# A change to a kernel

A Trainium2 kernel in Tile. Each change is traced through the code before it is run; then its result is given, and at the end why.

## The inputs

From the reference program:

~~~python
D_MODEL = 1024
BATCH = 1
SEQ = 1024
DEPTH = 2
N_MIXERS = 4
DN_ALPHA = (2.0 * DEPTH) ** 0.25
DN_BETA = (8.0 * DEPTH) ** -0.25
LN_EPS = 1e-5
GDN_HEADS = 8
GDN_DK = D_MODEL // GDN_HEADS
GDN_DV = D_MODEL // GDN_HEADS
GDN_CONV = 4
GDN_CHUNK = 64
RET_HEADS = 4
RET_DK = D_MODEL // RET_HEADS
RET_DV = 2 * D_MODEL // RET_HEADS
RET_CHUNK = 128
RET_ROPE_BASE = 10000.0
GMLP_CHUNK = 128
GMLP_WIDTH = 2 * D_MODEL
GMLP_GROUPS = 8
SB_HEADS = 16
SB_DH = D_MODEL // SB_HEADS
SB_BLOCK = 128
FFN_HIDDEN = ((8 * D_MODEL // 3 + 255) // 256) * 256
FFN_CONV = 3
kernel_name = 'hybrid_interleaved_gdn_ret_gmlp_sb_trunk'
F32 = jnp.float32
_drawn_inputs = setup_inputs
def setup_inputs(seed: int = 0) -> dict:
    key = jax.random.key(seed)
    ks = jax.random.split(key, 32)
    D, F = D_MODEL, FFN_HIDDEN
    def nrm(i, shape, scale):
        return jax.random.normal(ks[i], shape, F32) * scale
    gdn_qkv = 2 * GDN_HEADS * GDN_DK + GDN_HEADS * GDN_DV
    gdn_in = gdn_qkv + GDN_HEADS * GDN_DV + 2 * GDN_HEADS
    ret_in = 2 * RET_HEADS * RET_DK + 2 * RET_HEADS * RET_DV
    a_vals = jax.random.uniform(ks[14], (GDN_HEADS,), F32, 1.0, 16.0)
    dt = jnp.exp(jax.random.uniform(ks[15], (GDN_HEADS,), F32, math.log(1e-3), math.log(1e-1)))
    return {
        'x': nrm(0, (BATCH, SEQ, D), 1.0),
        'c': nrm(1, (BATCH, D), 1.0),
        'cond_w': nrm(2, (D, D), D ** -0.5),
        'cond_b': nrm(3, (D,), 0.01),
        'ada_w': nrm(4, (DEPTH, D, 6 * D), 0.1 * D ** -0.5),
        'ada_b': nrm(5, (DEPTH, 6 * D), 0.01),
        'ln_g': 1.0 + nrm(6, (DEPTH, 2, D), 0.02),
        'ln_b': nrm(7, (DEPTH, 2, D), 0.02),
        'ffn_up': nrm(8, (DEPTH, D, 2 * F), D ** -0.5),
        'ffn_conv_w': nrm(9, (DEPTH, FFN_CONV, F), FFN_CONV ** -0.5),
        'ffn_conv_b': nrm(10, (DEPTH, F), 0.01),
        'ffn_down': nrm(11, (DEPTH, F, D), DN_BETA * F ** -0.5),
        'gdn_w_in': nrm(12, (D, gdn_in), D ** -0.5),
        'gdn_conv_w': nrm(13, (GDN_CONV, gdn_qkv), GDN_CONV ** -0.5),
        'gdn_a_log': jnp.log(a_vals),
        'gdn_dt_bias': dt + jnp.log(-jnp.expm1(-dt)),
        'gdn_norm_w': 1.0 + nrm(16, (GDN_DV,), 0.02),
        'gdn_w_out': nrm(17, (GDN_HEADS * GDN_DV, D), DN_BETA * (GDN_HEADS * GDN_DV) ** -0.5),
        'ret_w_in': nrm(18, (D, ret_in), D ** -0.5),
        'ret_w_out': nrm(19, (RET_HEADS * RET_DV, D), DN_BETA * (RET_HEADS * RET_DV) ** -0.5),
        'gmlp_w_in': nrm(20, (D, 2 * GMLP_WIDTH), D ** -0.5),
        'gmlp_ln_g': 1.0 + nrm(21, (GMLP_WIDTH,), 0.02),
        'gmlp_ln_b': nrm(22, (GMLP_WIDTH,), 0.02),
        'gmlp_w_s': nrm(23, (GMLP_GROUPS, GMLP_CHUNK, GMLP_CHUNK), GMLP_CHUNK ** -0.5),
        'gmlp_b_s': 1.0 + nrm(24, (GMLP_GROUPS, GMLP_CHUNK), 0.01),
        'gmlp_w_out': nrm(25, (GMLP_WIDTH, D), DN_BETA * GMLP_WIDTH ** -0.5),
        'sb_w_in': nrm(26, (D, 3 * D), D ** -0.5),
        'sb_w_out': nrm(27, (D, D), DN_BETA * D ** -0.5),
    }
def setup_inputs(seed=0):
    import zlib
    import numpy as np
    out = dict(_drawn_inputs(seed))
    spreads = {}
    factors = {'cond_b': 32.393, 'ada_b': 4.77, 'ffn_conv_b': 8.0, 'gdn_norm_w': 22.961}
    for name, (base, spread) in spreads.items():
        noise = np.random.default_rng([zlib.crc32(name.encode()), seed]).standard_normal(out[name].shape)
        drawn = base * np.exp(spread * noise) if base else spread * noise
        out[name] = __import__('jax').numpy.asarray(drawn.astype(out[name].dtype))
    for name, factor in factors.items():
        out[name] = (out[name] * factor).astype(out[name].dtype)
    return out
~~~

## The kernel

This version passes the check below. Parts that the changes do not touch are left out, as marked.

~~~python
import math
from contextlib import ExitStack, nullcontext
import numpy as np
import concourse.bass as bass
from concourse import mybir
from concourse._compat import with_exitstack
F32 = mybir.dt.float32
F32R = mybir.dt.float32r
AF = mybir.ActivationFunctionType
ALU = mybir.AluOpType
AX = mybir.AxisListType
P = 128
D = 1024
S = 1024
KT = D // P
HALF = 512
NCH = S // P
GH = 8
RH = 4
F = 2816
NF = F // P
HP = 3000
ABLK = ("11", "12", "22", "S1", "S2", "S3", "S4")
ALPHA = 4.0 ** 0.25
BAL = {"r11": 0, "r12": 0, "r22": 0, "rS1": 0, "rS2": 0, "rS3": 0, "rS4": 0, "rw21": 0, "rwT1": 0, "rwT2": 0, "rwT3": 0, "rwT4": 0, "rn": 0, "rh": 1, "011": 0, "012": 0, "022": 0, "0S1": 0, "0S2": 0, "0S3": 0, "0S4": 0, "0w21": 0, "0wT1": 0, "0wT2": 0, "0wT3": 0, "0wT4": 0, "0n": 1, "0h": 0, "f11": 0, "f12": 0, "f22": 0, "fS1": 0, "fS2": 0, "fS3": 0, "fS4": 0, "fw21": 0, "fwT1": 0, "fwT2": 0, "fwT3": 0, "fwT4": 0, "fn": 1, "fh": 0, "gw": 99, "gh": 0, "gn": 3, "b1": 0, "b2": 0, "b3": 0, "b4": 0, "bT": 0, "ba": 0, "rw11": 0, "rw22": 0, "0w11": 0, "0w22": 0, "fw11": 0, "fw22": 0}
LN_EPS = 1e-5
@with_exitstack
def trunk_kernel(ctx: ExitStack, tc, A):
    nc = tc.nc
    pe, act, dve, pool, sp = nc.tensor, nc.scalar, nc.vector, nc.gpsimd, nc.sync
    cp = ctx.enter_context(tc.tile_pool(name="cp", bufs=1))
    sb = ctx.enter_context(tc.tile_pool(name="sb", bufs=1))
    ps = ctx.enter_context(tc.tile_pool(name="ps", bufs=4, space=bass.MemoryType.PSUM))
    dr = ctx.enter_context(tc.tile_pool(name="dr", bufs=1, space=bass.MemoryType.DRAM))
    BUFS = {"hTa": 8, "hTb": 8, "qkv": 20, "aux": 4, "auh": 8, "lane": 4, "cv": 4, "ada": 1,
            "wr": 2, "wh": 2, "wl": 2, "t2": 3, "sm": 14, "sm2": 6, "st": 8, "s8": 6, "S": 6, "qx": 3, "fs": 1, "xT": 2}
    def tl(tag, shape, dt=F32, name=None):
        return sb.tile(shape, dt, tag=tag, name=name or tag, bufs=BUFS[tag])
    def two(tag, dt=F32, name=None):
        if tag in ("qkv", "auh"):
            return tl(tag, [P, HALF], dt, name), tl(tag, [P, HALF], dt, name)
        t = tl(tag, [P, 2, HALF], dt, name)
        return t[:, 0], t[:, 1]
    def ct(name, shape, dt=F32):
        return cp.tile(shape, dt, tag=name, name=name)
    def acc_tile():
        return ps.tile([P, HALF], F32, tag="acc", name="acc", bufs=4)
    def mm_tile():
        return ps.tile([P, HALF], F32, tag="mm", name="mm", bufs=2)
    def sc_tile():
        return ps.tile([P, HALF], F32, tag="sc", name="sc", bufs=2)
    def acc4():
        return [acc_tile(), acc_tile(), acc_tile(), acc_tile()]
    def bc(ap, n):
        return ap.unsqueeze(2).to_broadcast([ap.shape[0], ap.shape[1], n])
    def bm(ap, n):
        return ap.unsqueeze(1).to_broadcast([ap.shape[0], n, ap.shape[1]])
    def v4(ap):
        return ap.rearrange("p (c f) -> p c f", f=P)
    def flat(ap):
        return ap.rearrange("p a b -> p (a b)")
    def hs(half):
        return slice(half * HALF, (half + 1) * HALF)
    xs = [dr.tile([S, D], F32, tag=f"xs{i}", name=f"xs{i}") for i in range(3)]
    oTd = [dr.tile([GH, P, S], F32, tag="oTd0", name="oTd0")]
    def split(dst_h, dst_l, src, eng=dve):
        anchor["sp"] = act.activation(dst_h, src, AF.Copy)
        eng.tensor_tensor(dst_l, src, dst_h, ALU.subtract)
    anchor = {}
    def after(key):
        return tc.issue_after(anchor[key].ins) if key in anchor else nullcontext()
    def kn(ap):
        return ap.rearrange("p (k n) -> p k n", n=P)
    def load_w(src, tags=("wh", "wl"), raw="wr", eng=dve):
        wr = tl(raw, [P, D])
        anchor["w"] = sp.dma_start(wr, src)
        wh = tl(tags[0], [P, D], F32R, name="wh")
        wl = tl(tags[1], [P, D], F32R, name="wl")
        split(wh, wl, wr, eng)
        return kn(wh), kn(wl)
    def mm3(acc, w, k, hl, first, last, mm=pe.matmul):
        wh, wl = w
        mm(acc, wl[:, k], hl[0], start=first, stop=False)
        mm(acc, wh[:, k], hl[1], start=False, stop=False)
        mm(acc, wh[:, k], hl[0], start=False, stop=last)
    bg, pend = [], []
    bg_ps = [None]
    bg_tag = ["wr"]
    def bg_step(tile=mm_tile):
        bg_ps[0] = tile
        for p in pend:
            p[0] -= 1
        while pend and (pend[0][0] <= 0 or not bg):
            pend.pop(0)[1]()
            if not bg:
                break
        if bg:
            nxt = bg.pop(0)()
            if nxt:
                pend.append(list(nxt))
    rowq, rowp = [], []
    def row_step():
        if rowp:
            rowp.pop()()
        if rowq:
            nxt = rowq.pop(0)()
            if nxt:
                rowp.append(nxt[1])
    def gemm_feat(src, hT_, step=True):
        w = load_w(src)
        accs = [acc_tile() for _ in hT_]
        for a, ht in zip(accs, hT_):
            for k in range(KT):
                mm3(a, w, k, ht[k], k == 0, k == KT - 1)
        if step:
            bg_step(acc_tile)
        return accs
    cT = ct("cT", [P, KT])
    sp.dma_start(cT, A["cT"])
    dtb = ct("dtb", [P, GH])
    sp.dma_start(dtb, A["gdn_dt_bias"].to_broadcast([P, GH]))
    nea = ct("nea", [P, GH])
    sp.dma_start(nea, A["gdn_a_log"].to_broadcast([P, GH]))
    act.activation(nea, nea, AF.Exp)
    dve.tensor_scalar(nea, nea, -1.0, None, ALU.mult)
    ones = ct("ones", [P, P])
    pool.memset(ones, 1.0)
    mhalf = ct("mhalf", [P, NCH])
    pool.memset(mhalf, -0.5)
    phalf = ct("phalf", [P, NCH])
    pool.memset(phalf, 0.5)
    def col_sum(a, n, tile):
        pt = tile()
        for j in range(n):
            pe.matmul(pt[:, j:j + 1], a[:, j * P:(j + 1) * P], ones[:, 0:1], start=True, stop=True)
        return pt
    def by_cols(banks, w, v, k):
        for j, bank in enumerate(banks):
            pe.matmul(bank[:, 0:1], w[:, j * P:(j + 1) * P], v[:, k:k + 1], start=(k == 0), stop=(k == KT - 1))
    NV = 5
    a0 = tl("wr", [P, NV * P], name="mva")
    cbank = [acc_tile() for _ in range(KT - NV)]
    for k in range(KT):
        w = tl("hTa", [P, D], name="mvw")
        for hf in range(2):
            sp.dma_start(w[:, hs(hf)], A["cond_w"][k * P:(k + 1) * P, hs(hf)])
        wv = w[:, 0:NV * P]
        if k == 0:
            dve.tensor_scalar(a0, wv, cT[:, 0:1], None, ALU.mult)
        else:
            dve.scalar_tensor_tensor(a0, wv, cT[:, k:k + 1], a0, ALU.mult, ALU.add)
        by_cols(cbank, w[:, NV * P:], cT, k)
    vc = ct("vc", [P, VC["n"]])
    sp.dma_start(vc, A["vcols"])
    cst = ct("cst", [P, 3 * P])
    sp.dma_start(cst, A["cst"])
    ident, m_incl, m_low = [cst[:, i * P:(i + 1) * P] for i in range(3)]
    def vcol(name):
        a, n = VC[name]
        return vc[:, a:a + n]
    pt = col_sum(a0, NV, mm_tile)
    e = ct("e", [P, KT])
    for j, bank in enumerate(cbank):
        dve.tensor_add(e[:, NV + j:NV + 1 + j], bank[:, 0:1], vcol("cond_b")[:, NV + j:NV + 1 + j])
    dve.tensor_add(e[:, 0:NV], pt[:, 0:NV], vcol("cond_b")[:, 0:NV])
    act.activation(e, e, AF.Silu)
# ... lines 167 to 169 left out
    def bias_cols(i, j):
        return ada_b[:, i * 48 + j * 8:i * 48 + j * 8 + 8]
    def row_load(src, key=None, eng=sp, tag="auh"):
        t = two(tag, F32, "rowb")
        with after(key):
            for hf in range(2):
                eng.dma_start(t[hf], src[:, hs(hf)].to_broadcast([P, HALF]))
        return t
    def bg_ada(i, j, kind):
        box = {}
        def unit(nh, kp):
            wr = tl(bg_tag[0], [P, 2, HALF], name="mvw")
            c0 = j * D + nh * HALF
            sp.dma_start(wr, A["ada_w"][i, kp * 256:(kp + 1) * 256, c0:c0 + HALF].rearrange("(a p) n -> p a n", p=P))
            return 2 if bg_tag[0] == "xT" else 1, lambda: work(nh, kp, wr)
        def work(nh, kp, wr):
            if kp == 0:
                box["a"] = tl("ada", [P, HALF])
            a = box["a"]
            for kk in range(2):
                k = kp * 2 + kk
                if k == 0:
                    dve.tensor_scalar(a, wr[:, 0], e[:, 0:1], None, ALU.mult)
                else:
                    dve.scalar_tensor_tensor(a, wr[:, kk], e[:, k:k + 1], a, ALU.mult, ALU.add)
            if kp < KT // 2 - 1:
                return
            if kind == "col":
                if nh == 0:
                    vecs[i, j] = ct(f"v{i}{j}", [P, KT])
                gs = slice(4 * nh, 4 * nh + 4)
                v, b = vecs[i, j][:, gs], bias_cols(i, j)[:, gs]
                tp, pt = bg_ps[0](), tl("sm2", [P, 4], name="cs")
                for g in range(4):
                    pe.transpose(tp[:, g * P:(g + 1) * P], a[:, g * P:(g + 1) * P], ident)
                for g in range(4):
                    act.activation(a[:, g * P:(g + 1) * P], tp[:, g * P:(g + 1) * P], AF.Copy, accum_out=pt[:, g:g + 1])
# ... lines 207 to 210 left out
            else:
# ... lines 212 to 214 left out
                pt = bg_ps[0]()
                pe.matmul(pt, ones, a, start=True, stop=True)
                dve.scalar_tensor_tensor(g, pt, 1.0, g, ALU.add, ALU.add)
        for nh in range(2):
            for kp in range(KT // 2):
                bg.append(lambda nh=nh, kp=kp: unit(nh, kp))
    def fold(i, which, ln_idx):
        sh, sc = vecs[i, 3 * which], vecs[i, 1 + 3 * which]
        g = ln_gc[:, ln_idx * 8:ln_idx * 8 + 8]
        b = ln_bc[:, ln_idx * 8:ln_idx * 8 + 8]
        scale = ct(f"fs{i}{which}", [P, KT])
        shift = ct(f"fh{i}{which}", [P, KT])
        dve.tensor_mul(scale, sc, g)
        dve.tensor_mul(shift, sc, b)
        dve.tensor_add(shift, shift, sh)
        return scale, shift
    def build_one(tag, xts, scale, shift, f, eng=dve):
        pt = mm_tile()
        for t in range(4):
            pe.transpose(pt[:, t * P:(t + 1) * P], xts[t][:, f * P:(f + 1) * P], ident)
        tmp = tl("t2", [P, HALF])
        act.activation(tmp, pt, AF.Identity, bias=shift[:, f:f + 1], scale=scale[:, f:f + 1])
        ht = two(tag, F32R, "hT")
        split(ht[0], ht[1], tmp, eng)
        return ht
    def build_hT(tag, xts, scale, shift, fr=range(KT)):
        return [build_one(tag, xts, scale, shift, f) for f in fr]
    def load_row(src, half, t, key=None, tag="lane"):
        xt = tl(tag, [P, D], name="xt")
        r0 = half * HALF + t * P
        with after(key), after("w" if key is None else None):
            sp.dma_start(xt, src[r0:r0 + P, :])
        return xt
    def mma(acc, t, a, w, first, last, mm):
        sl = slice(t * P, (t + 1) * P)
        mm(acc, a[1][:, sl], w[0], start=first, stop=False)
        mm(acc, a[0][:, sl], w[1], start=False, stop=False)
        mm(acc, a[0][:, sl], w[0], start=False, stop=last)
    def normalize(xt, mv, on_act):
        if on_act:
            dve.scalar_tensor_tensor(mv[:, 2:3], mv[:, 0:1], -1.0, mv[:, 3:4], ALU.mult, ALU.mult)
            act.activation(xt, xt, AF.Identity, bias=mv[:, 2:3], scale=mv[:, 3:4])
        else:
            dve.tensor_scalar(xt, xt, mv[:, 0:1], mv[:, 3:4], ALU.subtract, ALU.mult)
    def proj_ln(half, nk, get_hl, wsrc, xsrc, G, key=None, final=None, hooks=(), per=2, tag="lane", done=None, then=()):
# ... lines 260 to 266 left out
        stats = [tl("st", [P, 2, 6]) for _ in range(4)]
        def mmt(acc, t, hl, w, kk, first, last):
            sl = slice(t * P, (t + 1) * P)
            wh, wl = w
            ns = slice(kk * 4, kk * 4 + 4)
            pe.matmul(acc, hl[1][:, sl], wh[:, ns], start=first, stop=False)
            pe.matmul(acc, hl[0][:, sl], wl[:, ns], start=False, stop=False)
            pe.matmul(acc, hl[0][:, sl], wh[:, ns], start=False, stop=last)
# ... lines 275 to 327 left out
    def ln_store(half, t, xts, dst, key):
        r0 = half * HALF + t * P
        anchor[key] = act.dma_start(dst[r0:r0 + P, :], xts[t])
    def gain_rows(n, key, tag="auh"):
        return [row_load(A[nm][n:n + 1, :], key, sp, tag) for nm in ("ln_g", "ln_b")]
    xg = [dr.tile([S, D], F32, tag=f"xg{i}", name=f"xg{i}") for i in range(3)]
    def bg_gain(n, src, dst, tag="lane"):
        gb = []
        def unit(c, r):
            if r == 0:
                gb[:] = [tl("auh", [P, HALF], name="gb") for _ in range(2)]
                with after("wi") if tag == "xT" else nullcontext():
                    for t, nm in zip(gb, ("ln_g", "ln_b")):
                        sp.dma_start(t, A[nm][n:n + 1, hs(c)].to_broadcast([P, HALF]))
            x = tl(tag, [P, HALF], name="xg")
            rs = slice(r * P, r * P + P)
            with after("wi") if tag == "xT" else nullcontext():
                sp.dma_start(x, src[rs, hs(c)])
            if r == 7:
                return gain(x, rs, c)
            return 1, lambda: gain(x, rs, c)
        def gain(x, rs, c):
            pool.tensor_tensor(x, x, gb[0], ALU.mult)
            pool.tensor_tensor(x, x, gb[1], ALU.add)
            (sp if tag == "lane" else pool).dma_start(dst[rs, hs(c)], x)
# ... lines 353 to 355 left out
    def ln_hooks(half, xts, tag, vecs2, out, dst, key, npool=0):
        def build(f):
            out.append(build_one(tag, xts, *vecs2(), f, pool if f < npool else dve))
        return ([lambda f=f: build(f) for f in range(KT)]
                + [lambda t=t: ln_store(half, t, xts, dst, key) for t in range(4)])
    def build_T(B, xts, scale, shift, tags):
# ... lines 362 to 365 left out
        def put(nm, k, src, eng=dve):
            t = two(tags[nm], F32R, nm)
            split(t[0], t[1], src, eng)
            B[nm][k] = t
        def load(f, tag):
            pt = mm_tile()
            for t in range(4):
                pe.transpose(pt[:, t * P:(t + 1) * P], xts[t][:, f * P:(f + 1) * P], ident)
            tmp = tl(tag, [P, HALF], name="bt")
            act.activation(tmp, pt, AF.Identity, bias=shift[:, f:f + 1], scale=scale[:, f:f + 1])
            return tmp
# ... lines 377 to 382 left out
        one = tl("S", [P, P], F32R, name="one")
        act.activation(one, ident, AF.Copy)
        def whole(b, k):
            pt = mm_tile()
            for i, x in enumerate(B[b][k]):
                pe.matmul(pt, one, x, start=(i == 0), stop=(i == 1))
            return pt
        def rest():
            for k in range(4):
                t1, b22 = raw[k]
                x11 = whole("11", k)
                dve.tensor_sub(b22, b22, t1)
                put("T3", k, b22, pool if BAL["b3"] & 1 << k else dve)
                dve.tensor_add(b22, b22, x11)
                put("T2", k, b22, pool if BAL["bT"] & 1 << k else dve)
                dve.tensor_sub(t1, t1, x11)
                put("T1", k, t1, pool if BAL["b1"] & 1 << k else dve)
                dve.tensor_sub(b22, whole("21", k), b22)
                put("T4", k, b22)
# ... lines 402 to 414 left out
        act.activation(oh, acc, AF.Copy, scale=w[:, 3:4])
# ... lines 416 to 421 left out
    def ssq_tile(ti, tr):
        o = feats[ti]
        r = ssq[ti] = ct(f"ssq{ti}", [P, NCH])
        for half in range(2):
# ... lines 426 to 430 left out
            for c in range(4):
                n = half * 4 + c
                cs = slice(c * P, (c + 1) * P)
                act.activation(sq[:, cs], pt[:, cs], AF.Square, accum_out=r[:, n:n + 1])
        if ti < GH:
            dve.tensor_scalar(r, r, 1e-6, 1e-6 * P, ALU.add, ALU.mult)
        else:
            dve.tensor_scalar(r, r, 1e-6, None, ALU.add)
    sc1 = ct("v01", [P, KT])
    sh1 = ct("v00", [P, KT])
    hT = [[], []]
    first = [None, GH, GH + 1, 0]
    ws = []
    accs = [None, None]
    mw = {}
    raw1 = []
    AB = 4 * GH
    def load_first(n):
        ti = first[n]
        raw1.append(tl("hTa", [P, KT * AB if ti is None else D], name="wr"))
        sp.dma_start(raw1[n], A["gdn_wab"] if ti is None else A["gdn_wqkv"][ti])
    def split_first(n):
        if first[n] is None:
            w = tl("wh", [P, KT * AB], F32R, name="wab")
            act.activation(w, raw1[n], AF.Copy)
            wv, rv = [t.rearrange("p (k n) -> p k n", n=AB) for t in (w, raw1[n])]
            dve.tensor_tensor(wv[:, :, AB // 2:], rv[:, :, AB // 2:], wv[:, :, AB // 2:], ALU.subtract)
            ws.append(wv)
            return
        tags = ("wh", "wl") if n == 1 else ("aux", "aux")
        w = [tl(tags[0], [P, D], F32R, name="wh"), tl(tags[1], [P, D], F32R, name="wl")]
        split(w[0], w[1], raw1[n])
        ws.append((kn(w[0]), kn(w[1])))
    def mod_loads(g):
        w = mw[g] = [tl("hTb" if g < 2 else "qkv", [P, HALF] if g > 1 else [P, 2, HALF], name="mvw") for _ in range(4 if g < 2 else 8)]
        for j, t in enumerate(w):
            sp.dma_start(t, A["ada0"][g][:, 2 * j:2 * j + 2] if g < 2 else A["ada0"][g][:, j])
    def mod_mul(g):
        w = mw[g]
        n = 3 * P if g == 0 else HALF
        a = tl("t2", [P, HALF], name="mva")[:, 0:n]
        bank = sc_tile() if g == 0 else None
        for k in range(KT):
            wk = w[k // 2][:, k % 2] if g < 2 else w[k]
            if k == 0:
                dve.tensor_scalar(a, wk[:, 0:n], e[:, 0:1], None, ALU.mult)
            else:
                dve.scalar_tensor_tensor(a, wk[:, 0:n], e[:, k:k + 1], a, ALU.mult, ALU.add)
            if g == 0:
                by_cols([bank], wk[:, n:], e, k)
        return a, bank
    def mod_sum(g, a, bank):
        c0 = 2 * g
        c = slice(c0, c0 + 2)
        if g == 0:
            pt = col_sum(a, 3, sc_tile)
            dve.tensor_add(sh1[:, 1:2], bank[:, 0:1], bias_cols(0, 0)[:, 1:2])
            dve.tensor_add(sh1[:, 0:1], pt[:, 2:3], bias_cols(0, 0)[:, 0:1])
        else:
            pt = col_sum(a, 4, mm_tile)
            dve.tensor_add(sh1[:, c], pt[:, 2:4], bias_cols(0, 0)[:, c])
        dve.scalar_tensor_tensor(sc1[:, c], pt[:, 0:2], 1.0, bias_cols(0, 1)[:, c], ALU.add, ALU.add)
    def mod_cols(g):
        mod_sum(g, *mod_mul(g))
    xT = {}
    def turn(half, f):
        pt = mm_tile()
        for t in range(4):
            pe.transpose(pt[:, t * P:(t + 1) * P], xt[half][t][f // 4][:, f % 4 * P:(f % 4 + 1) * P], ident)
        return pt
    def hold(half, fs):
        for f in fs:
            if half == 0 and f > 3:
                if f % 2 == 0:
                    xT["w"] = tl("wr", [P, 2, HALF], name="xT")
                t = xT["w"][:, f % 2]
            else:
                t = tl("auh" if half else "xT", [P, HALF], name="xT")
            act.activation(t, turn(half, f), AF.Copy)
            xT[half, f] = t
    def first_h(half, f):
        src = xT[half, f] if (half, f) in xT else turn(half, f)
        tmp = tl("t2", [P, HALF])
        act.activation(tmp, src, AF.Identity, bias=sh1[:, f:f + 1], scale=sc1[:, f:f + 1])
        ht = two(("hTa", "hTb")[half], F32R, "hT")
        split(ht[0], ht[1], tmp)
        hT[half].append(ht)
    def first_mm(half, f, n):
        if accs[half] is None:
            accs[half] = [sc_tile(), sc_tile()] if half else acc4()
        acc, ht, last = accs[half][n], hT[half][f], f == KT - 1
        if n:
            mm3(acc, ws[n], f, ht, f == 0, last)
        else:
            pe.matmul(acc[0:AB], ws[0][:, f], ht[0], start=(f == 0), stop=False)
            pe.matmul(acc[0:AB], ws[0][:, f], ht[1], start=False, stop=last)
    def first_k(half, f):
        first_h(half, f)
        for n in range(2 if half else 4):
            first_mm(half, f, n)
    xt = [[tl("lane", [P, 2, HALF], name="xt") for _ in range(4)], [[None, None] for _ in range(4)]]
    xt[0] = [(t[:, 0], t[:, 1]) for t in xt[0]]
    def load_x(half, c):
        for t in range(4):
            if half:
                xt[1][t][c] = tl("auh", [P, HALF], name="xt")
            r0 = half * HALF + t * P
            sp.dma_start(xt[half][t][c], xin[r0:r0 + P, hs(c)])
    mod_loads(0)
    load_x(0, 0)
    for n in range(4):
        load_first(n)
    mod_loads(1)
    load_x(0, 1)
    m0 = mod_mul(0)
    split_first(0)
    hold(0, range(2, 4))
    for f in range(2):
        xT[0, f] = turn(0, f)
    mod_sum(0, *m0)
    for f in range(2):
        first_h(0, f)
        split_first(1 + f)
        for k in range(f + 1):
            first_mm(0, k, 1 + f)
        if f:
            first_mm(0, 1, 1)
        first_mm(0, f, 0)
    split_first(3)
    for f in range(2):
        first_mm(0, f, 3)
    mod_cols(1)
    hold(0, range(4, 8))
    mod_loads(2)
    load_x(1, 0)
    first_k(0, 2)
    first_k(0, 3)
    mod_cols(2)
    hold(1, range(4))
    mod_loads(3)
    load_x(1, 1)
    first_k(0, 4)
    first_k(0, 5)
    mod_cols(3)
    for f in range(4):
        first_k(1, f)
    first_k(0, 6)
    first_k(0, 7)
    for f in range(4, 8):
        first_k(1, f)
    abh = []
    prevs = {}
    def first_out(n, half, acc):
        ti = first[n]
        if ti is None:
            t = tl("cv", [P, 516], name="ab")
            act.activation(t[0:AB, 0:HALF], acc[0:AB], AF.Copy)
            abh.append(t)
            return
        if half == 0:
            feats[ti] = two("qkv", F32, "qkv")
        prevs[ti] = conv_half(ti, acc, half, feats[ti], prevs.get(ti))
    for half in range(2):
        for n, acc in enumerate(accs[half]):
            first_out(n, half, acc)
    m_lowr = ct("m_lowr", [P, P], F32R)
    act.activation(m_lowr, m_low, AF.Copy)
    def c64(name, dt=F32):
        return ct(name, [P, NCH, GH], dt)
    U, DT, R, St = {}, {}, {}, {}
    cj, ir = {}, {}
    RTX = {}
    clk = [0.0]
    pin = [None]
    events = {}
    def pq(inst, cost):
        if pin[0] is not None:
            tc.add_manual_dep(inst.ins, pin[0].name,
                              mybir.DependencyInfo(mybir.DependencyClass.NoSync, mybir.DependencyReason.DATA),
                              reason="issue order")
        pin[0] = inst.ins
        clk[0] += cost
    COST = {32: 0.067, 64: 0.119, 128: 0.224, HALF: 0.229}
    def pm(out, lhsT, rhs, start=True, stop=True, cost=None):
        pq(pe.matmul(out, lhsT, rhs, start=start, stop=stop), cost or COST[out.shape[-1]])
    def ptr(out, src):
        pq(pe.transpose(out, src, ident), 0.109)
    def after_ev(*names):
        return ("ev", names)
    def emit(name, lat=0.0):
        events[name] = clk[0] + lat
    def run(todo):
        pin[0] = None
        live_streams = [[pr, g, 0.0, None] for pr, g in todo]
        while live_streams:
            best = None
            nxt = None
            for s in live_streams:
                if s[3] is not None:
                    if callable(s[3]):
                        if s[3]():
                            s[3], s[2] = None, clk[0]
                    elif all(n in events for n in s[3]):
                        s[2], s[3] = max(events[n] for n in s[3]), None
                if s[3] is not None:
                    continue
                if s[2] <= clk[0] + 1e-9:
                    if best is None or s[0] < best[0]:
                        best = s
                elif nxt is None or s[2] < nxt:
                    nxt = s[2]
            if best is None:
                assert nxt is not None, [(s[1].__name__, s[1].gi_frame.f_lineno, s[3], free) for s in live_streams]
                clk[0] = nxt
                continue
            r = next(best[1], "end")
            if r == "end":
                live_streams.remove(best)
            elif isinstance(r, list):
                live_streams += [[pr, g, clk[0], None] for pr, g in r]
            elif isinstance(r, tuple):
                best[3] = r[1]
            elif callable(r):
                best[3] = r
            else:
                best[2] = clk[0] + r
    def fx(ti, n):
        return feats[ti][n // 4][:, n % 4 * P:(n % 4 + 1) * P]
    def q4s(q4):
        return slice(q4 * 4, (q4 + 1) * 4)
    free = {"qkv": 20 - 2 * (len(first) - 1), "lane": 4, "aux": 0, "auh": 8, "t2": 3, "xT": 2}
    def take(tag, n):
        while free[tag] < n:
            yield lambda: free[tag] >= n
        free[tag] -= n
    def give(tag, n):
        free[tag] += n
# ... lines 668 to 671 left out
    def gates():
        for q4 in range(2):
            pt = mm_tile()
            for c in range(4):
                pq(pe.transpose(pt[:, c * P:c * P + AB], abh[q4][0:AB, c * P:(c + 1) * P], ident[0:AB, 0:AB]), 0.109)
            pv = v4(pt)
            cs = slice(q4 * 4, (q4 + 1) * 4)
# ... lines 679 to 696 left out
        pt = mm_tile()
        for j, m in enumerate((m_incl, m_low, ones)):
            pm(pt[:, j * 64:(j + 1) * 64], m, flat(g64))
        act.activation(eg.rearrange("p a c h -> p (a c h)"), pt[:, 0:192], AF.Exp)
        dve.tensor_scalar(negc, egc, -1.0, None, ALU.mult)
    Ld = dr.tile([GH, P, S], F32, tag="Ld", name="Ld")
    mneg = ct("mneg", [P, P])
    dve.tensor_scalar(mneg, m_incl, 1e30, -1e30, ALU.mult, ALU.add)
    def decay(h):
        home = "auh" if h > 3 else "t2"
        for q4 in range(2):
# ... lines 708 to 712 left out
            pt = acc_tile() if h > 3 else sc_tile()
            pm(pt, m_lowr, gm[1], start=True, stop=False)
            pm(pt, m_lowr, gm[0], start=False, stop=True)
            dve.tensor_tensor(U[h][:, q4s(q4)], v4(pt), bm(mneg, 4), ALU.add)
            give(home, 2)
    def t_decay(p):
        yield after_ev(("g",), ("DD", p - 1), ("T", p // 2 - 1))
        for h in pairs[p]:
            yield from take("aux", 1)
            U[h] = tl("aux", [P, NCH, P], name="U")
            yield from decay(h)
        yield LAT["mm"]
        for h in pairs[p]:
            act.activation(flat(U[h]), flat(U[h]), AF.Exp)
            sp.dma_start(Ld[h], flat(U[h]))
        emit(("DD", p), LAT["exp"])
    def t_path(g):
        heads = quads[g]
        X = None
        if g:
            yield after_ev(*[("Sh", h) for h in quads[g - 1]])
        for hh, h in enumerate(heads):
# ... lines 735 to 759 left out
            if X is None:
                yield from take("lane", 1)
                X = tl("lane", [P, 32, 32], name="X")
# ... lines 763 to 768 left out
        Y = tl("lane", [P, 32, 32], name="Y")
        dve.transpose(flat(Y), flat(X))
        T = tl("lane", [P, 32, 32], name="T")
# ... lines 772 to 782 left out
        RX = tl("lane", [P, 32, 32], name="RX")
        dve.transpose(flat(RX), flat(T))
        TP = tl("lane", [P, 32, 32], name="TP")
        act.activation(TP, T.rearrange("p i j -> p j i"), AF.Copy)
        TX = tl("lane", [P, 32, 32], name="TX")
# ... lines 788 to 791 left out
    def rx(h, n):
        return R[h][n // 4][:, n % 4 * P:n % 4 * P + P]
    def dx_(h, n):
        return DT[h, n // 4][:, n % 4 * P:n % 4 * P + P]
    def t_chain(p):
# ... lines 797 to 804 left out
        RX, TX = RTX[p // 2]
        cx = p % 2 * 16
        yield from take("lane", 1)
        def block(out, src):
            if p % 2:
                dve.tensor_copy(out, src)
            else:
                act.activation(out, src, AF.Copy)
# ... lines 813 to 916 left out
        tiles = two(home, F32, "DT")
# ... lines 918 to 930 left out
    def vrx(h, n):
        return fx(2 * GH + h, n)
# ... lines 933 to 996 left out
        pt = acc_tile()
        for c in range(4):
            ptr(pt[:, c * P:(c + 1) * P], o[:, c])
        act.activation(d, v4(pt), AF.Copy, scale=norm_w)
# ... lines 1001 to 1009 left out
    zd = dr.tile([GH, P, S], F32, tag="zd", name="zd")
    def ssq_late(ti):
        yield LAT["ssq"]
        ssq_tile(ti, ptr)
        if ti in away:
            give("xT", 1)
            emit(("st", ti))
        else:
            emit(("f", ti), 1.0)
    qd = dr.tile([3 * GH, P, S], F32, tag="qd", name="qd")
    away = []
    def load_q(p):
        for h in pairs[p]:
            yield after_ev(("st", h), ("T0", p), ("T0", p - 1))
            yield from take("lane", 1)
            feats[h] = two("lane", F32, "q")
            for half in range(2):
                sp.dma_start(feats[h][half], qd[h, :, hs(half)])
            emit(("f", h), LAT["ld"])
    def filler(items):
        wnext = []
        def fetch(i):
            parked = set()
            for j, (kind, ti) in enumerate(items):
                if kind == "s":
                    parked.add(ti)
                elif kind == "h" or (kind == "c" and ti in parked):
                    continue
                if j >= i:
                    wnext.append(load_w(A["gdn_wz" if kind == "z" else "gdn_wqkv"][ti]))
                    return
        for i, (kind, ti) in enumerate(items):
# ... lines 1042 to 1096 left out
    LAT = {"kk": 4.4, "v": 6.0, "exp": 3.2, "ld": 6.0, "g1": 12.0, "gm": 3.2, "mm": 2.2, "T": 6.0, "X": 11.0, "fs": 5.3, "T0": 10, "t1": 3.4, "t2": 3.3, "t3": 3.0, "D": 2.7, "s1": 1.4, "s2": 1.3, "s3": 1.6, "tail": 14.0, "ssq": 9.3, "fv": 4.0}
# ... lines 1098 to 1100 left out
    K, V = GH, 2 * GH
# ... lines 1102 to 1128 left out
    def out_hl(raws):
        done = {}
        def get(half, k):
            hl = done.pop((half, k), None)
            if hl is None:
                hl = two("hTb", F32R, "hl")
                split(hl[0], hl[1], raws[k][half])
                if len(raws) == GH:
                    done[half, k] = hl
            return hl
        return get
    def c_of(q, a, b):
        if b is None:
            return a
        dve.tensor_tensor(b, a, b, ALU.add)
        return b
    wpre, wnext_up, far = {}, [], [False]
    def preload():
        while wnext_up:
            u = wnext_up.pop(0)
            wpre[u.offset] = load_w(u, *([("hTb", "hTb")] if far[0] else []))
    def strassen(hT0, xts, scale, shift, items, tags=("hTb", "hTb", "qkv", "qkv", "aux"), direct=False, late=()):
        B = {"11": hT0[:4], "21": hT0[4:]}
        nblk = [0]
        nacc = [0]
        def mm_on(*a, **kw):
            return pe.matmul(*a, skip_group_check=True, **kw)
        held = {}
        def side(n, s):
            out = []
            for u in items[n][:2]:
                w = held.pop(u.offset, None) or wpre.pop(u.offset, None) or load_w(u, *([(tags[0], tags[0])] if n and not s and far[0] else []))
                if n == 0 and s == 0:
                    held[u.offset] = w
                X = acc_tile()
                for i, b in enumerate((("11", "21"), ("12", "22"))[s]):
                    for k in range(4):
                        mm3(X, w, k + 4 * i, B[b][k], i == 0 and k == 0, i == 1 and k == 3)
                out.append(X)
            return out
        ahead, sinks = {}, {}
        for n in (1, 0):
            X = side(n, 0)
# ... lines 1172 to 1184 left out
        def block(src):
            n = nblk[0]
            nblk[0] += 1
            t = tl(("wh", "wl")[n % 2], [P, 2, HALF], F32R, name="wb")
            split(t[:, 0], t[:, 1], src)
            return kn(t[:, 0]), kn(t[:, 1])
        def prod(src, b, onto=None, w=None):
            w = w or block(src)
            if onto is None:
                nacc[0] += 1
                acc = (acc_tile, acc_tile, sc_tile)[nacc[0] % 3]()
            else:
                acc = onto
            for k in range(4):
                mm3(acc, w, k, B[b][k], onto is None and k == 0, k == 3, mm_on if onto is not None else pe.matmul)
            return acc
        def psub(x, y, op=ALU.subtract):
            t = mm_tile()
            dve.tensor_tensor(t, x, y, op)
            return t
        def drain(n):
            for _ in range(min(n, len(late))):
                late.pop(0)()
        def wino(n, sink):
# ... lines 1209 to 1214 left out
            def copy_of(X, tag="cv"):
                t = tl(tag, [P, 516] if tag == "cv" else [P, HALF], name="pc")[:, 0:HALF]
                act.activation(t, X, AF.Copy)
                return t
            X = prod(a11, "11")
# ... lines 1220 to 1223 left out
            Z = prod(s1, "T1")
# ... lines 1225 to 1247 left out
        for n in range(2):
# ... lines 1249 to 1253 left out
            X = side(n, 1)
# ... lines 1255 to 1273 left out
    def ablk_of(src, tag="cv"):
        def ablk(nm, j):
            raw = tl(tag, [P, 516 if tag == "cv" else HALF], name="ar")[:, 0:HALF]
            anchor["w"] = anchor["a"] = sp.dma_start(raw, src[j, ABLK.index(nm)])
            return raw
        return ablk
    def proj_gen(nj, ablk, wsrc, slots, xsrc, G, final, ln_next, tag, ltags, dst, key, mm=pe.matmul, gate=None):
# ... lines 1281 to 1286 left out
        C, X, R = {}, {}, {}
        def keep(which, j):
            t = slots[which]
            if t == "qkv":
                return tl(t, [P, HALF], name="Bw")
            if j % 2 == 0:
                box[which] = tl(t, [P, 2, HALF], name="Bw")
            return box[which][:, j % 2]
        src = {"11": "11", "21": "21", "T1": "12", "T2": "22", "T3": "11", "T4": "21"}
        def load_b(bn, j):
            if bn not in src:
                return
            if bn == "11":
                t = C[j] = keep("c", j)
            elif bn == "T2":
                t = X[j] = keep("x", j)
            else:
                t = R[bn, j] = tl("qkv", [P, HALF], name="Br")
            m = src[bn]
            anchor["w"] = sp.dma_start(t, wsrc[(m[1] == "2") * 1, j][:, hs((m[0] == "2") * 1)])
# ... lines 1307 to 1349 left out
        def xh(half, t, nh):
            x = xts[half][t]
            return x[nh] if isinstance(x, tuple) else x[:, hs(nh)]
        def finish(half, t, nh, c):
            dve.tensor_tensor(c, c, G[nh], ALU.mult)
            xv = xh(half, t, nh)
            dve.scalar_tensor_tensor(xv, xv, ALPHA, c, ALU.mult, ALU.add)
            dve.bn_stats(stats[half][t][:, nh], xv)
# ... lines 1358 to 1378 left out
        def f1(t, acc):
            act.activation(p1[t], acc, AF.Copy)
        def f2(t, acc):
            if gate:
                c = tl("qkv", [P, HALF], name="c")
                dve.tensor_add(c, acc, p1[t])
                c11.append(c)
                return
            dve.tensor_add(p1[t], acc, p1[t])
            later.append(lambda: finish(0, t, 0, p1[t]))
            later.append(lambda: norm(0, t))
        def f5(t, acc):
            act.activation(p5[t], acc, AF.Copy)
        def f6(t, acc):
            u2.append(tl("cv", [P, 516], name="u2")[:, 0:HALF])
            if gate:
                dve.tensor_add(u2[t], acc, p1[t])
            else:
                act.activation(u2[t], acc, AF.Copy)
        def f3(t, acc):
            dve.tensor_add(u2[t], acc, u2[t])
            later.append(lambda: finish(0, t, 1, u2[t]))
            if gate:
                later.append(lambda: norm(0, t))
        def f7(t, acc):
            act.activation(u2[t], acc, AF.Copy)
            later.append(lambda: dve.tensor_add(p5[t], u2[t], p5[t]))
            if gate:
                later.append(lambda: dve.tensor_add(p5[t], p5[t], p1[t]))
            later.append(lambda: finish(1, t, 1, p5[t]))
        def f4(t, acc):
            if gate:
                dve.tensor_add(acc, acc, p1[t])
            finish(1, t, 0, acc)
            norm(1, t)
# ... lines 1414 to 1420 left out
        def mm_on(*args, **kw):
            return pe.matmul(*args, skip_group_check=True, **kw)
        def pm_on(*args, **kw):
            pq(mm_on(*args, **kw), 0.216)
# ... lines 1425 to 1500 left out
    def proj_st(g):
        while True:
            try:
                next(g)
            except StopIteration as e:
                return e.value
    def layer_tail(i, mix, wout, xsrc, x_mid, x_out, ln_next, final):
# ... lines 1508 to 1533 left out
        ad = dr.tile([NF // 2, 7, P, HALF], F32, tag=f"ad{i}", name=f"ad{i}")
# ... lines 1535 to 1538 left out
            def gate_start():
                g.extend(tl("lane", [P, D], name="g") for _ in range(2))
                def gate(q, a, b):
                    dst = g[q // 2][:, hs(q % 2)]
                    if b is None:
                        act.activation(dst, a, AF.Copy)
                    else:
                        dve.tensor_tensor(dst, a, b, ALU.add)
                return gate
# ... lines 1548 to 1561 left out
            def conv():
                for q in (1, 3, 0, 2) if fp == 0 else range(4):
                    if fp < 2:
                        late.append(lambda q=q: conv_q(q))
                    else:
                        conv_q(q)
            def store(nm, q):
                sp.dma_start(ad[fp, ABLK.index(nm)], o[q])
# ... lines 1570 to 1584 left out
                            def one(d=d, x=x, y=y, op=op, nm=nm):
                                (dve if fp == 0 else pool).tensor_tensor(o[d], o[x], o[y], op)
                                store(nm, d)
# ... lines 1588 to 1596 left out
        slots = {"c": "hTa", "x": "qkv"}
# ... lines 1598 to 1604 left out
        pt = mm_tile()
# ... lines 1606 to 1613 left out
    def next0():
        if not fbox:
            while bg or pend:
                bg_step()
            fbox["f"] = fold(1, 0, 1)
        return fbox["f"]
# ... lines 1620 to 1627 left out
    def trig(h, j):
        key = j or ("q", h)
        if key not in cs:
            cs[key] = [two("auh", F32, "trig") for _ in range(2)]
            for i, t in enumerate(cs[key]):
                for hf in range(2):
                    sp.dma_start(t[hf], (A["trig"][i] if j else A["trigq"][h, i])[:, hs(hf)])
        return cs[key]
    qd = dr.tile([2, RH, 2, P, S], F32, tag="qd", name="qd")
    gd = dr.tile([16, P, S], F32, tag="gd", name="gd")
    od = dr.tile([8, 7, P, HALF], F32, tag="od", name="od")
# ... lines 1639 to 1660 left out
    def gate_item(u):
        def start():
            def sink(q, a, b):
                c = c_of(q, a, b) if b is not None else tl("cv", [P, 516], name="sg")[:, 0:HALF]
                act.activation(c, a if b is None else c, AF.Silu)
                act.dma_start(gd[u + q // 2][:, hs(q % 2)], c)
            return sink
        return A["ret_wg"][u], A["ret_wg"][u + 1], start, None
# ... lines 1669 to 1672 left out
    B = strassen(h0, xts, sc_r, sh_r, [gate_item(0), gate_item(2)] + mixed, ("hTa", "aux", "qkv", "qkv", "hTa"), True)
# ... lines 1674 to 1727 left out
    def core(h):
# ... lines 1729 to 1770 left out
        emit(("core", h))
    def ret_back(h, n, po):
        st = tl("st", [P, 2, 6], name="rst")
        dve.bn_stats(st[:, 0], po)
# ... lines 1775 to 1780 left out
        on = tl("t2", [P, HALF], name="on")
        dve.tensor_scalar(on, po, mv[:, 0:1], mv[:, 3:4], ALU.subtract, ALU.mult)
        s4 = slice(n % 4 * P, (n % 4 + 1) * P)
        def pair_view(t):
            return t.rearrange("p (j a f) -> p a j f", a=2, f=P)
        def blk(nm):
            return od[2 * h:2 * h + 2, ABLK.index(nm), :, s4].rearrange("j p t -> p j t")
# ... lines 1788 to 1795 left out
        pt = mm_tile()
# ... lines 1797 to 1812 left out
    def load_qk(h, j):
        out = []
        for hf in range(2):
            t = two(("aux", "auh")[j], F32, "qk")
            for d in range(2):
                sp.dma_start(t[d], qd[j, h, d][:, hs(hf)])
            out.append(t)
        return out
    RL = {"v": 2.57, "q": 5.9, "f": 3.35, "p": 0.55, "c": 2.75, "b": 3.21, "o": 4.42}
    va = [[] for _ in range(RH)]
    def ret_fill():
        for h in range(RH):
            for half in range(2):
                yield from ret_v(h, half)
        while bg or pend:
            bg_step()
        for r in mix[0]:
            if r == "P2":
                return
            yield r
    def start_out():
        slots = {"c": "hTb", "x": "hTb"}
        mix.append(proj_gen(8, ablk_of(od, "qkv"), A["ret_wout"], slots, xg[0], rows[1, 2], None,
                            lambda: mix[1], "hTa", ("qkv", "hTb", 4, 4, "r"), xs[2], ("mid", 1), pm, lambda j: after_ev(("ob", j // 2))))
        assert next(mix[0]) == "ops"
# ... lines 1838 to 1863 left out
_PARTS = [("cond_b", 8), ("ada_b", 96), ("ln_g", 32), ("ln_b", 32), ("gdn_conv", 96), ("norm_w", 1),
          ("ffn_conv0", 3 * NF), ("ffn_conv1", 3 * NF), ("ffn_convb0", NF), ("ffn_convb1", NF), ("zeta", RH)]
VC = {}
# ... lines 1867 to 1871 left out
def _units(w):
    k, n = w.shape
    return w.reshape(k // P, P, n // P, P).transpose(2, 1, 0, 3).reshape(n // P, P, (k // P) * P)
def _kunits(w):
    k, n = w.shape
    return w.reshape(k // 256, 2, P, n // HALF, HALF).transpose(3, 0, 2, 1, 4).reshape(n // HALF, k // 256, P, 1024)
def _cols(v):
    return v.reshape(-1, P).T
def _constants():
# ... lines 1881 to 1895 left out
    c["trigq"] = (tr[None] * np.tile(xi, (1, S // P))[:, None, None, :]).astype(f)
# ... lines 1897 to 1935 left out
def kernel(**inputs):
# ... lines 1937 to 1941 left out
    for name, a in _layout({k: np.asarray(v) for k, v in inputs.items()}).items():
        a = np.ascontiguousarray(a)
        arrays[f"in_{name}"] = a
        A[name] = nc.dram_tensor(f"in_{name}", a.shape, mybir.dt.from_np(a.dtype), kind="ExternalInput").ap()
    A["out"] = nc.dram_tensor("out_0_dram", (S, D), F32, kind="ExternalOutput").ap()
# ... lines 1947 to 1951 left out
~~~

## The check

Each version is built for the chip and then run in the instruction-level simulator with its race detector on. The run must end, and the outputs must be finite and agree with the reference within bounds. A version can fail by a data race, a semaphore race, a deadlock, NaN or inf, wrong values, a read of memory that it has not written, or a refusal by the build. The simulator fills memory that was never written with NaN and refuses most reads of bytes that still belong to an earlier tile. Tile gives a tile its slot at its first write; tiles of one tag take their slots in the order in which the code first writes them, while other ready work may be reordered; a deadlock over slots is found when the kernel is built.

## Change 1, to the kernel above

~~~diff
--- before.py
+++ after.py
@@ -440,14 +440,14 @@
     sh1 = ct("v00", [P, KT])
     hT = [[], []]
     first = [None, GH, GH + 1, 0]
-    ws = []
+    ws = {}
     accs = [None, None]
     mw = {}
-    raw1 = []
+    raw1 = {}
     AB = 4 * GH
     def load_first(n):
         ti = first[n]
-        raw1.append(tl("hTa", [P, KT * AB if ti is None else D], name="wr"))
+        raw1[n] = tl("hTa", [P, KT * AB if ti is None else D], name="wr")
         sp.dma_start(raw1[n], A["gdn_wab"] if ti is None else A["gdn_wqkv"][ti])
     def split_first(n):
         if first[n] is None:
@@ -455,12 +455,12 @@
             act.activation(w, raw1[n], AF.Copy)
             wv, rv = [t.rearrange("p (k n) -> p k n", n=AB) for t in (w, raw1[n])]
             dve.tensor_tensor(wv[:, :, AB // 2:], rv[:, :, AB // 2:], wv[:, :, AB // 2:], ALU.subtract)
-            ws.append(wv)
+            ws[n] = wv
             return
         tags = ("wh", "wl") if n == 1 else ("aux", "aux")
         w = [tl(tags[0], [P, D], F32R, name="wh"), tl(tags[1], [P, D], F32R, name="wl")]
         split(w[0], w[1], raw1[n])
-        ws.append((kn(w[0]), kn(w[1])))
+        ws[n] = (kn(w[0]), kn(w[1]))
     def mod_loads(g):
         w = mw[g] = [tl("hTb" if g < 2 else "qkv", [P, HALF] if g > 1 else [P, 2, HALF], name="mvw") for _ in range(4 if g < 2 else 8)]
         for j, t in enumerate(w):
@@ -537,46 +537,54 @@
             r0 = half * HALF + t * P
             sp.dma_start(xt[half][t][c], xin[r0:r0 + P, hs(c)])
     mod_loads(0)
+    load_first(1)
     load_x(0, 0)
-    for n in range(4):
-        load_first(n)
+    load_first(0)
+    load_first(2)
+    load_first(3)
     mod_loads(1)
+    load_x(1, 0)
+    mod_loads(2)
     load_x(0, 1)
+    mod_loads(3)
+    load_x(1, 1)
     m0 = mod_mul(0)
     split_first(0)
-    hold(0, range(2, 4))
+    split_first(1)
     for f in range(2):
         xT[0, f] = turn(0, f)
     mod_sum(0, *m0)
     for f in range(2):
         first_h(0, f)
-        split_first(1 + f)
-        for k in range(f + 1):
-            first_mm(0, k, 1 + f)
-        if f:
-            first_mm(0, 1, 1)
         first_mm(0, f, 0)
-    split_first(3)
-    for f in range(2):
-        first_mm(0, f, 3)
-    mod_cols(1)
-    hold(0, range(4, 8))
-    mod_loads(2)
-    load_x(1, 0)
+        first_mm(0, f, 1)
+    for n in (2, 3):
+        split_first(n)
+        for f in range(2):
+            first_mm(0, f, n)
+    hold(0, range(2, 4))
+    m1 = mod_mul(1)
+    hold(1, range(2))
+    first_k(1, 0)
+    first_k(1, 1)
+    mod_sum(1, *m1)
     first_k(0, 2)
     first_k(0, 3)
-    mod_cols(2)
-    hold(1, range(4))
-    mod_loads(3)
-    load_x(1, 1)
+    hold(1, range(2, 4))
+    m2 = mod_mul(2)
+    first_k(1, 2)
+    first_k(1, 3)
+    hold(0, range(4, 8))
+    mod_sum(2, *m2)
     first_k(0, 4)
     first_k(0, 5)
-    mod_cols(3)
-    for f in range(4):
-        first_k(1, f)
-    first_k(0, 6)
-    first_k(0, 7)
-    for f in range(4, 8):
+    m3 = mod_mul(3)
+    first_k(1, 4)
+    first_k(1, 5)
+    mod_sum(3, *m3)
+    for f in (6, 7):
+        first_k(0, f)
+    for f in (6, 7):
         first_k(1, f)
     abh = []
     prevs = {}
~~~

### Trace

Step 1. The hunks, in order.
- `ws = {}`, `raw1 = {}`: list to dict, keyed by n.
- `load_first`: `raw1[n] = tl("hTa", ...)`, tag hTa (8 slots).
- `split_first`: `ws[n] = ...`, tags wh, wl (2 each) and aux (4).
- Load block: `load_first(1)` is moved ahead of `load_x(0, 0)`. `load_x(1, 0)`, `mod_loads(2)`, `mod_loads(3)` and `load_x(1, 1)` are moved ahead of all compute. Tags hTa, hTb, qkv (20), auh (8), lane (4).
- Compute block: `split_first(1)` earlier; `mod_cols(g)` is split into `mod_mul` and `mod_sum`; `hold(1, range(4))` becomes `hold(1, range(2))` and `hold(1, range(2, 4))` with `first_k(1, 0)`, `first_k(1, 1)`, `mod_sum(1, *m1)`, `first_k(0, 2)` and `first_k(0, 3)` between. Tags t2, xT, wr, auh, hTa, hTb; PSUM mm (2), sc (2), acc (4).

Step 2. Dict keys. The load order is now 1, 0, 2, 3, and appending would have misplaced the entries. `raw1[n]` is set and read under the same n, and `ws[n]` likewise. `first_mm(0, f, 1)` reads `ws[1]` after `split_first(1)`; n = 2 and 3 are split at the top of their own loop. Each key exists before its read, so this closes.

Step 3. hTa. Eight `mvw` tiles for `cond_w` come first, then four raw tiles, then the eight `hT[0]` pairs. Each raw tile's DMA waits for a `cond_w` tile's readers, which depend on nothing later. With four raw tiles live, `hT[0]` f = 0..3 fill the other four slots; f = 4 needs a raw tile released, and `split_first(3)` precedes it. No cycle.

Step 4. hTb. `mod_loads(0)` and `mod_loads(1)` take 4 + 4 = 8. The new early `first_k(1, 0)` needs a ninth. mw[0] has been read by `mod_mul(0)` and its `by_cols`, so four slots return; mw[1] follows after `mod_mul(1)`, which stands before `first_k(1, 0)`. Eight pairs of `hT[1]` then fit.

Step 5. qkv. `mod_loads(2)` and `mod_loads(3)` are eight [P, HALF] tiles each, 16 of 20, with the printed first_out tiles coming later. Holding both sets at once fits.

Step 6. Which columns of `sh1` and `sc1` are ready? `mod_sum(0)` writes 0:2, and `first_k(1, 0)` and `first_k(1, 1)` use f = 0 and 1. `mod_sum(1)` writes 2:4 before f = 2, 3 of either half; `mod_sum(2)` writes 4:6 before f = 4, 5; `mod_sum(3)` writes 6:8 before f = 6, 7. No column is read unwritten.

Step 7. sc banks. `mod_mul(0)` takes one and `col_sum` in `mod_sum(0)` the other; both are read out in `mod_sum(0)`. `accs[1]` then takes two at `first_k(1, 0)`. acc: three `cbank` tiles are drained into `e`, then `acc4` takes four. Both fit.

Step 8. mm in the early part. `turn(0, 0)` and `turn(0, 1)` hold both mm slots across `mod_sum(0)`, which uses `sc_tile`, so it does not need mm. `first_h(0, f)` reads them into t2. `hold(0, range(2, 4))` then copies into two xT slots, a tag of two. Nothing blocks here.

Step 9. auh. `load_x(1, 0)` first-writes four tiles `xt[1][t][0]`, t = 0..3. `load_x(1, 1)` now first-writes four more, `xt[1][t][1]`. That is 8 of 8 slots. The next first write of this tag is in `hold(1, range(2))`: `t = tl("auh" if half else "xT", [P, HALF], name="xT")`, written by `act.activation(t, turn(half, f), AF.Copy)`. It is the ninth auh tile and needs one of the eight released.

Step 10. When is any of the eight released? `turn(1, f)` reads `xt[half][t][f // 4]` for all four t. Tiles with index 0 are read by f = 0, 1, 2, 3; tiles with index 1 by f = 4..7. So no auh tile is free before `turn(1, 3)` has transposed. In the old order only four input tiles were live when `hold(1, range(4))` took its four, 4 + 4 = 8, and `load_x(1, 1)` came after `turn(1, 3)`. That headroom is gone.

Step 11. Can `turn(1, 2)` and `turn(1, 3)` run ahead of the blocked copies, since ready work may be reordered? Each opens with `pt = mm_tile()`, tag mm, bufs=2. In code order the mm tiles are: `turn(1, 0)`, `turn(1, 1)`, then `col_sum(a, 4, mm_tile)` of `mod_sum(1)`, then `turn(0, ...)` or copies as needed, then `turn(1, 2)`. `turn(1, 0)` can fill one slot. Its only reader is the ACT copy into the ninth auh tile, which cannot start. `turn(1, 1)` fills the second slot; its copy wants the tenth auh tile. The third mm tile, that of `mod_sum(1)`, has no slot, and the later tiles of the tag are first written after it. So `turn(1, 2)` can never be written.

Step 12. Does `first_k(0, 2)` offer a way out? It takes `xT[0, 2]`, already held in SBUF, and no auh slot; it depends on `mod_sum(1)`, itself stuck on mm. `first_k(1, 0)` reads `xT[1, 0]`, the blocked tile. Neither releases auh or mm.

Step 13. Could earlier auh users matter? Row loads elsewhere partly lie in omitted lines; further live auh tiles could only tighten the count. Eight slots come from `"auh": 8`, and both `load_x(1, ...)` calls certainly fill them.

Step 14. The cycle: copy of `turn(1, 0)` waits for an auh slot; that waits for the readers `turn(1, 2)` and `turn(1, 3)`; those wait for an mm slot; that waits for the copy of `turn(1, 0)`. It holds on every schedule, since first writes of a tag keep code order.

Step 15. Weighing. Other moved reads (columns, weights, hTb, qkv, sc) close. The only fault found is the slot cycle over auh and mm, certain and met while the kernel is being scheduled, before any simulation. The forecast is a deadlock reported by the build.

Verdict before the run: it deadlocks (chance of passing: 4 in 100).

### Result

The version deadlocked.

~~~text
DeadlockException: Deadlock detected!
Tile xT_358 (needed by I-364, InstActivation from kernel.py::509) is waiting for a slot of tag 'auh' of pool 'sb' (bufs=8); all of that tag's slots are held by xt_197, xt_199, xt_201, xt_203, xt_241, xt_243, xt_245, xt_247.
Tile mm_394 (needed by I-395, InstMatmult from kernel.py::135) is waiting for a slot of tag 'mm' (without tag= or offset=, a tile's tag is its name) of pool 'ps' (bufs=2); all of that tag's slots are held by mm_359, mm_366.
If the tiles on a line above must be live at the same time, raise bufs= for their tag or give some of them another tag.
  line 1955, in kernel: with _tile.TileContext(nc, schedule_with_timeline_sim=True) as tc:
~~~

## Trying a fix

Step 14 found it: `xt_197` to `xt_247` are its eight `auh` tiles, `xT_358` the ninth, `mm_359` and `mm_366` its two turns, `mm_394` the `col_sum` tile. `first_h` can read a turn from PSUM itself, so `hold(1, range(2))` is the line to drop; the early loads stay.

~~~diff
--- before.py
+++ after.py
@@ -565,5 +565,4 @@
     hold(0, range(2, 4))
     m1 = mod_mul(1)
-    hold(1, range(2))
     first_k(1, 0)
     first_k(1, 1)
~~~

`first_k(1, 0)` and `first_k(1, 1)` now turn into mm and read it into t2, with columns 0 and 1 ready after `mod_sum(0)`. t2 holds `m1` and two temporaries, three of three. In `hold(1, range(2, 4))` both turns fit the two mm slots, so `turn(1, 3)` releases four `auh` tiles and the two copies start. The remaining risk is a later fault in left-out lines; a pass is likely. Chance of passing: 86 in 100.

The patched version passed the check.

The run confirms that without `hold(1, range(2))` the build and the check complete; the patched version was not run on a chip. The patch cures the fault and keeps every early load. It gives up the SBUF copies of two turns, so these wait in mm until `first_h` reads them. Moving `load_x(1, 1)` below `hold(1, range(2, 4))` would also fit the count, untested here, but gives up one early load.

## Why change 1 failed

The rule that decides the case comes from the stated check: a tile takes its slot at its first write, and first writes of one tag keep code order. Reordering other ready work therefore cannot lift `turn(1, 2)` over `turn(1, 0)` and `turn(1, 1)`, which hold both mm slots; the `col_sum` of `mod_sum(1)` is only the first mm tile to wait behind them. The original kernel was protected because `hold(1, range(4))` stood before `load_x(1, 1)`, so its four copies met only four input tiles.

On a chip. The build stops while the instructions are being ordered, so no program exists and nothing reaches a chip.

The trace in hindsight. The forecast was right. Steps 9 to 11 decided it, and the message bears them out.

In step 11 the entry "`turn(0, ...)` or copies as needed" stands for no mm tile: `first_k(0, 2)` and `first_k(0, 3)` read tiles already held under xT, so `turn(1, 2)` comes directly after the `col_sum` of `mod_sum(1)` in the tag's order.

Step 13 touched left-out lines, but only to say that more live auh tiles would tighten the count; the message lists eight `xt_` holders and no other, which settles that doubt.

The closures of steps 3 to 8 for later tiles were not run in the failing version, because the build stopped. The patched version keeps the same loads and passed, so the check found no second fault in it.

To carry over. When a load is hoisted above the code that retires its tag's earlier tiles, recount that tag's live tiles at each later first write. Where the count exceeds `bufs`, follow the blocked write to every slot that its operands keep, here those of mm, and see whether the releasing readers wait for one of them.
